# A change to a kernel

A Trainium2 kernel in raw Bass. Each change is traced through the code before it is run; then its result is given, and at the end why.

## The inputs

From the reference program:

~~~python
D_MODEL = 1024
BATCH = 1
SEQ = 256
DEPTH = 2
DEC_BATCH = 1
DEC_SEQ = 32
PAST_LEN = 256
CHUNK = 64
N_AB_LAYERS = (DEPTH + 1) // 2
N_RET_LAYERS = DEPTH // 2
EPS = 1e-6
GLA_HEADS = 4
GLA_DK = 64
GLA_DV = 128
GLA_QK = GLA_HEADS * GLA_DK
A_WIDTH = GLA_HEADS * GLA_DV
GLA_GATE_RANK = 16
GLA_TAU = 16.0
A_COLS = 2 * GLA_QK + A_WIDTH + GLA_GATE_RANK + A_WIDTH
A_SPLITS = [GLA_QK, 2 * GLA_QK, 2 * GLA_QK + A_WIDTH, 2 * GLA_QK + A_WIDTH + GLA_GATE_RANK]
RWKV_HEADS = 8
RWKV_N = 64
B_WIDTH = RWKV_HEADS * RWKV_N
RWKV_DECAY_LORA = 64
RWKV_A_LORA = 64
RWKV_GATE_LORA = 128
RWKV_GN_EPS = 64e-5
B_COLS = 3 * B_WIDTH + RWKV_DECAY_LORA + RWKV_A_LORA + RWKV_GATE_LORA
B_SPLITS = [B_WIDTH, 2 * B_WIDTH, 3 * B_WIDTH, 3 * B_WIDTH + RWKV_DECAY_LORA,
            3 * B_WIDTH + RWKV_DECAY_LORA + RWKV_A_LORA]
RET_HEADS = 4
RET_DK = D_MODEL // RET_HEADS
RET_DV = 2 * D_MODEL // RET_HEADS
RET_QK = RET_HEADS * RET_DK
RET_V = RET_HEADS * RET_DV
D_FF = 2816
~~~

The reference program's inputs, by name, type and shape:

~~~text
x_prompt: float32 [1, 256, 1024]
x_sample: float32 [1, 32, 1024]
state_gla: float32 [1, 1, 4, 64, 128]
state_rwkv: float32 [1, 1, 8, 64, 64]
state_shift: float32 [1, 1, 1, 1792]
state_ret: float32 [1, 1, 4, 256, 512]
norm_mix: float32 [2, 1024]
norm_ffn: float32 [2, 1024]
norm_final: float32 [1024]
ab_w_in: float32 [1, 1024, 3344]
ab_w_out: float32 [1, 1024, 1024]
gla_w_gate2: float32 [1, 16, 256]
gla_b_gate: float32 [1, 256]
gla_norm: float32 [1, 128]
rwkv_mu: float32 [1, 1792]
rwkv_w0: float32 [1, 512]
rwkv_w2: float32 [1, 64, 512]
rwkv_a0: float32 [1, 512]
rwkv_a2: float32 [1, 64, 512]
rwkv_g2: float32 [1, 128, 512]
rwkv_k_k: float32 [1, 512]
rwkv_k_a: float32 [1, 512]
rwkv_r_k: float32 [1, 8, 64]
rwkv_gn_g: float32 [1, 512]
rwkv_gn_b: float32 [1, 512]
ret_w_in: float32 [1, 1024, 6144]
ret_gn_g: float32 [1, 2048]
ret_gn_b: float32 [1, 2048]
ret_w_out: float32 [1, 2048, 1024]
ffn_w1: float32 [1, 1024, 2816]
ffn_w3: float32 [1, 1024, 2816]
ffn_w2: float32 [1, 2816, 1024]
moe_router: float32 [1, 1024, 8]
moe_w1: float32 [1, 8, 1024, 2816]
moe_w3: float32 [1, 8, 1024, 2816]
moe_w2: float32 [1, 8, 2816, 1024]
~~~

## The kernel

This version passes the check below. Parts that the changes do not touch are left out, as marked.

~~~python
from contextlib import ExitStack
import numpy as np
import concourse.bass as bass
from concourse import mybir
from concourse.alu_op_type import AluOpType as ALU
ACT = mybir.ActivationFunctionType
F32 = mybir.dt.float32
I32 = mybir.dt.int32
AX_X = mybir.AxisListType.X
P = 128
D, KD = 1024, 8
TP, TS = 256, 32
T = TP + TS
C = 32
NCH = T // C
GROUPS = [(0, 128), (128, 128), (256, 32)]
# ... lines 17 to 23 left out
RINGX = 11
# ... lines 25 to 35 left out
def const_array():
# ... lines 37 to 61 left out
    last = np.array([255, 127, 31])
# ... lines 63 to 73 left out
VEC = {}
_n = 0
for _name, _w in ROWS:
    if _name == "ret_gn_g":
        _n = P
    VEC[_name] = (_n, _w)
    _n += _w
NVEC = _n
class Tally:
    def __init__(self, sem, name=""):
        self.sem, self.name, self.base, self.k, self.i, self.per = sem, name, 0, 0, None, 0
    def enter(self, i, per):
        self.base, self.k, self.i, self.per = self.base + self.k, 0, i, per
    def leave(self, n):
        assert self.k in (0, self.per), (self.name, self.k, self.per)
        self.base, self.k, self.i = self.base + self.per * n, 0, None
    def value(self, d=0):
        v = self.base + self.k + d
        return v if self.i is None else self.i * self.per + v
    def low(self, d=0):
        return self.base + self.k + d
    def made(self, ins, n=1):
        ins.then_inc(self.sem, n)
        self.k += n
        return ins
    def wait(self, eng, d=0):
        eng.wait_ge(self.sem, self.value(d))
    def next(self, eng, n=1):
        self.k += n
        eng.wait_ge(self.sem, self.value())
    def link(self, eng, ins):
        self.made(ins)
        eng.wait_ge(self.sem, self.value())
SEMAPHORES = """
    unit_used slot_free ret_stored rounds_known squares square_sums normed in_const in_rows vec_turned in_x
    x_copied x_turned first_block in_lora ga_block gate_in gate_blocks lora_in gate_out lora_out lora_mixed
    gla_evac gla_feats gla_scores gla_turned gla_vt gla_kx gla_updates gla_masked gla_states gla_o gla_osq
# ... lines 111 to 123 stand in the diff
RW_PER = dict(unit_used=3, rw_evac=3, rw_ksq=1, rw_ksum=1, rw_state_in=1, rw_state_turned=1, rw_feats=1, rw_turned=3,
              rw_plain=1, rw_state_put=1, rw_tok=3, rw_bkx=3, rw_scores=3, rw_scored=3, rw_q=1, rw_squared=12, rw_power=12,
              rw_grow=12, rw_grown=12, rw_akv=1, rw_x=1, rw_gh=1, rw_ghs=1, rw_mn=3, rw_z=1, rw_yi=1, rw_mns=3, rw_step=8,
              rw_state=9, rw_zs=1, rw_ys=1, rw_final=1, rw_y=1, rw_mean=1, rw_ysq=1, rw_var=1, rw_read=1, rw_kroot=1,
              rw_yis=1, rw_out=1, rw_centred=1, rw_root=1, dve_chain=17)
FFN_PER = dict(unit_used=6, first_block=6, ffn_made=6, ffn_silu=6)
DOWN_PER = dict(unit_used=3)
RET_PER = dict(unit_used=6, first_block=6, ret_done=1, ret_evac=12, ret_vturned=1, ret_rotated=1, ret_kturned=1, ret_scores=1,
               ret_vtok=1, ret_ktok=1, ret_att=1, ret_state_in=16, ret_o=1, ret_states=1, ret_stated_p=1, ret_stated_s=1, ret_osb=1, ret_mean=1,
               ret_osq=1, ret_var=1, ret_centred=1, ret_root=1, ret_buffer=1, dve_chain=5)
X_PER = dict(x_give=1, x_taken=1, x_h=1, x_read=11, slot_free=33, x_y=1, x_added=8, x_out=8, x_silu=11)
def program(nc, a, o):
    with ExitStack() as ctx:
        layer0 = ExitStack()
        def sb(name, shape, where=ctx, dt=F32):
            return where.enter_context(nc.sbuf_tensor(name, shape, dt))
        ps = ctx.enter_context(nc.psum_tensor("ps", [P, 8, 512], F32))
        sem = {}
# ... lines 142 to 145 left out
        ring = sb("ring", [P, RING, KD * 256])
        const = sb("const", [P, const_layout()[1]])
        rows = sb("rows", [P, 2, P])
        vec = sb("vec", [P, NVEC])
        omka = sb("omka", [P, 4])
        xT = sb("xT", [P, KD, T])
        hT = sb("hT", [P, KD, T])
        yT = sb("yT", [P, KD, T])
        rstd = sb("rstd", [P, 2, T])
        w_router = sb("w_router", [P, KD, NEXP])
        def K(name, lo=0, n=None):
            at, w = const_layout()[0][name]
            return const[:, at + lo:at + (w if n is None else lo + n)]
        def V(name, j=0, n=1):
            return vec[:, VEC[name][0] + j:VEC[name][0] + j + n]
        epsb = sb("epsb", [P, 8])
        def eps(e):
            return epsb[:, (EPS, 64e-5, None, 1e-5).index(e):][:, 0:1]
# ... lines 164 to 224 left out
        R = ExitStack()
        yR = sb("yR", [P, 16, T], R)
        rqk = sb("rqk", [P, 4, T], R)
        rvf = sb("rvf", [P, 4, T], R)
        rgf = sb("rgf", [P, 4, T], R)
        rrot = sb("rrot", [P, 4, T], R)
        rrt = sb("rrt", [P, 4, T], R)
        rqs = sb("rqs", [P, 2, TS], R)
        rV = sb("rV", [P, 3, 512], R)
        rK = sb("rK", [P, 3, 256], R)
        ratt = sb("ratt", [P, 416], R)
        ro = sb("ro", [P, 4, T], R)
        rosq = sb("rosq", [P, 4, T], R)
        rS0 = sb("rS0", [P, 2, 512], R)
        rS = sb("rS", [P, 2, 2, 512], R)
# ... lines 240 to 264 left out
        W1, W3, W2, W_RET, W_RETO = (a[n][0].rearrange("(k p) n -> p k n", p=P) for n in ("ffn_w1", "ffn_w3", "ffn_w2", "ret_w_in", "ret_w_out"))
# ... lines 266 to 272 left out
        def _(sp):
            used = Tally(sem["unit_used"], "unit_used")
            unit = [0, None, 0]
            def load(parts):
                sent, i, per = unit
                if sent >= RING or i is not None:
                    need = max(sent - RING + 1, 1)
                    sp.wait_ge(sem["unit_used"], need if i is None else i * per + need)
                slot = sent % RING
                for n, (dst, src) in enumerate(parts):
                    sp.dma_start(dst(slot), src).then_inc(arrived[slot], 16)
                unit[0] += 1
            def columns(w, c0, n, k0=0):
                return [(lambda s: ring[:, s, 0:KD * n].rearrange("p (k n) -> p k n", k=KD), w[:, k0:k0 + KD, bass.ds(c0, n)])]
            load(columns(W_IN, LORA, 256))
            with sp.Fori(0, 2) as i:
                unit[1:] = [i, 6]
                for c in (QA, KA):
                    load(columns(W_IN, i * 128 + c, 128))
                for c in (VA, VA + 128, OGA, OGA + 128):
                    load(columns(W_IN, i * 256 + c, 128))
            unit[:] = [unit[0] + 6, None, 0]
            with sp.Fori(0, 4) as i:
                unit[1:] = [i, 3]
                for c in (RB, KB, VB):
                    load(columns(W_IN, i * 128 + c, 128))
            unit[:] = [unit[0] + 9, None, 0]
            for j in range(4):
                load(columns(W_OUT, 256 * j, 256))
            for j in range(2):
                load(columns(W1, 256 * j, 256))
                load(columns(W3, 256 * j, 256))
            with sp.Fori(0, 3) as i:
                unit[1:] = [i, 18 // 3]
                for q in range(3):
                    load(columns(W1, i * 768 + (512 + 256 * q), 256))
                    load(columns(W3, i * 768 + (512 + 256 * q), 256))
            unit[:] = [unit[0] + 12, None, 0]
            def down(k, half):
                return [(lambda s: ring[:, s, 0:1024].rearrange("p (k n) -> p k n", k=2), W2[:, k, 512 * half:512 * half + 512])]
            for half in range(2):
                load(down(slice(0, 2), half))
                with sp.Fori(0, 3) as i:
                    unit[1:] = [i, 3]
                    for q in range(3):
# ... lines 318 to 333 stand in the diff
            with sp.Fori(0, count_rounds(sp)) as r:
                with sp.Fori(0, NEXP) as e:
                    turn = r * NEXP + e
                    for k in range(33):
                        sp.wait_ge(sem["slot_free"], turn * 33 + (k + 1))
                        if k < 22:
                            w = X3 if k % 2 else X1
                            dst = xring[:, k % RINGX, :].rearrange("p (k n) -> p k n", k=KD)
                            src = w[bass.ds(e, 1), :, :, 256 * (k // 2):256 * (k // 2) + 256][0]
                        else:
                            dst = xring[:, k % RINGX, :].rearrange("p (k n) -> p k n", k=2)
                            src = X2[bass.ds(e, 1), :, 2 * (k - 22):2 * (k - 22) + 2, :][0]
                        sp.dma_start(dst, src).then_inc(x_arrived[k % RINGX], 16)
        @block.tensor
        def _(pe):
            t = {n: Tally(s, n) for n, s in sem.items()}
            unit = [0, None, 0]
            def take():
                k, i, per = unit
                v = 16 * (k // RING + 1)
                pe.wait_ge(arrived[k % RING], v if i is None else i * (16 * per // RING) + v)
                unit[0] += 1
                return k % RING
            def gemm(out, slot, c0, width, rhs, start=True, stop=True, ks=KD, m=P):
                w = ring[:, slot, 0:ks * width].rearrange("p (k n) -> p k n", k=ks)
                for k in range(ks):
                    ins = nc.tensor.matmul(out, w[:, k, c0:c0 + m], rhs[:, k, :], start=start and k == 0, stop=stop and k == ks - 1)
                return ins
            def enter(i, per, units):
                for n, p in per.items():
                    t[n].enter(i, p)
                unit[1:] = [i, units]
            def leave(n, per):
                for name in per:
                    t[name].leave(n)
                unit[0] += (n - 1) * unit[2]
                unit[1:] = [None, 0]
# ... lines 371 to 373 left out
                    ins = nc.tensor.matmul(ps[:, 7, 0:T], K("ones"), yT[:, k, :], start=k == 0, stop=k == KD - 1)
# ... lines 375 to 378 left out
            nc.tensor.transpose(ps[:, 0, 0:99], rows[0:99, 0, :], K("ident")[0:99, 0:99])
# ... lines 380 to 385 left out
                    ins = nc.tensor.transpose(ps[:, 2 + k % 4, g0:g0 + n], xrow[0:n, g, k * P:(k + 1) * P], K("ident")[0:n, 0:n])
# ... lines 387 to 410 left out
            t["lora_out"].wait(pe)
            with pe.Fori(0, 2) as i:
                enter(i, GLA_PER, 6)
                for b in range(6):
                    if b >= 2:
                        t["gla_evac"].wait(pe, b - 1)
# ... lines 417 to 425 left out
                t["gla_evac"].wait(pe)
                for g, (g0, n) in enumerate(GROUPS):
                    for j, src in enumerate((gf[:, 3, g0:g0 + n], gx[:, 2, g0:g0 + n], gx[:, 3, g0:g0 + n])):
                        ins = nc.tensor.transpose(ps[0:n, 4 + g, j * P:(j + 1) * P], src, K("ident"))
# ... lines 430 to 452 left out
                nc.tensor.matmul(ps[:, 3, 0:T], K("ones"), go[:, 0, :], start=True, stop=True)
# ... lines 454 to 456 left out
            with pe.Fori(0, 4) as i:
                enter(i, RW_PER, 3)
                for b in range(3):
                    if b == 2:
                        t["rw_evac"].wait(pe, 1)
# ... lines 462 to 471 left out
                        ins = nc.tensor.transpose(ps[0:n, 5 + g, j * P:(j + 1) * P], src[:, g0:g0 + n], K("ident"))
                    t["rw_turned"].made(ins)
                t["rw_evac"].wait(pe)
# ... lines 475 to 522 left out
                for g, (g0, n) in enumerate(GROUPS):
                    for h in range(2):
                        b, c0 = ((1, 0), (1, 256), (0, 0))[g]
# ... lines 526 to 561 left out
                    ins = nc.tensor.transpose(ps[:, 2 + s2, 0:P], rst[:, slot, :], K("ident"))
# ... lines 563 to 570 left out
            t["shifts_turned"].made(nc.tensor.transpose(ps[0:28, 0, 0:P], shiftb[:, :, :].rearrange("p s j -> p (s j)"), K("ident")))
            t["mixed"].next(pe)
            for j in range(4):
                s = take()
                for c in range(2):
                    b = 2 * j + c
                    if b >= 4:
                        pe.wait_ge(sem["abo_added"], b - 3)
                    ins = gemm(ps[:, 1 + b % 4, 0:T], s, 128 * c, 256, yT)
                    t["unit_used" if c else "first_block"].made(ins)
            pe.wait_ge(sem["abo_added"], 8)
            norm()
            def ffn_up(first):
                for b in range(4):
                    if not first:
                        t["ffn_silu" if b < 2 else "ffn_made"].next(pe)
                    if b % 2 == 0:
                        s = take()
                    t["unit_used" if b % 2 else "first_block"].made(gemm(ps[:, b, 0:T], s, 128 * (b % 2), 256, hT))
            ffn_up(True)
            ffn_up(False)
            with pe.Fori(0, 3) as i:
                enter(i, FFN_PER, 6)
                for q in range(3):
                    ffn_up(False)
            leave(3, FFN_PER)
            def ffn_down(k, half, first, last):
                s = take()
                w = ring[:, s, 0:1024].rearrange("p (k n) -> p k n", k=2)
                for x in range(2):
                    for n in range(4):
                        ins = nc.tensor.matmul(ps[:, 4 - 4 * half + n, 0:T], w[:, x, n * P:(n + 1) * P], gT[:, k + x, :],
                                               start=first and x == 0, stop=last and x == 1)
                t["unit_used"].made(ins)
                return ins
            t["ffn_made"].next(pe, 2)
            for half in range(2):
                ffn_down(0, half, True, False)
                with pe.Fori(0, 3) as i:
                    enter(i, DOWN_PER, 3)
                    for q in range(3):
                        ffn_down(i * 6 + (2 + 2 * q), half, False, False)
                leave(3, DOWN_PER)
# ... lines 614 to 646 stand in the diff
                    c = slice(j * P, (j + 1) * P)
                    nc.tensor.matmul(ps[:, 4 + j, 0:256], rV[:, 0, c], ratt[:, 0:256], start=True, stop=False, skip_group_check=True)
                    nc.tensor.matmul(ps[:, 4 + j, 128:256], rV[:, 1, c], ratt[:, 256:384], start=False, stop=True, skip_group_check=True)
                    nc.tensor.matmul(ps[:, 4 + j, 256:T], rV[0:TS, 2, c], ratt[0:TS, 384:416], start=True, stop=False, skip_group_check=True)
# ... lines 651 to 684 stand in the diff
                for k in range(KD):
                    ins = nc.tensor.matmul(ps[0:n, 0, 8 * g:8 * g + 8], hT[:, k, g0:g0 + n], w_router[:, k, :], start=k == 0, stop=k == KD - 1)
                if g == 0:
                    t["slot_free"].made(ins, RINGX)
            t["logits"].made(ins)
            for g, (g0, n) in enumerate(GROUPS):
                for k in range(KD):
                    ins = nc.tensor.transpose(ps[0:n, 1 + 2 * g + k // 4, (k % 4) * P:(k % 4 + 1) * P], hT[:, k, g0:g0 + n], K("ident"))
            t["frames_turned"].made(ins)
            t["picked"].next(pe)
            for g, (g0, n) in enumerate(GROUPS):
                for g2 in range(g):
                    nc.tensor.matmul(ps[0:n, 7, 8 * g:8 * g + 8], K("ones", 0, n), pick[:, g2, 0:NEXP], start=g2 == 0, stop=False)
                nc.tensor.matmul(ps[0:n, 7, 8 * g:8 * g + 8], K("before", 0, n)[0:n], pick[0:n, g, 0:NEXP], start=g == 0, stop=True)
            for g, (g0, n) in enumerate(GROUPS):
                ins = nc.tensor.matmul(ps[:, 7, 32:40], K("ones")[0:n], pick[0:n, g, 0:NEXP], start=g == 0, stop=g == 2)
            t["placed"].made(ins)
            pe.wait_ge(sem["rounds_known"], 1)
            pe.wait_ge(sem["frames_tok"], 1)
            def gather():
                for k in range(KD):
                    for g, (g0, n) in enumerate(GROUPS):
                        ins = nc.tensor.matmul(ps[:, 4 + k // 4, (k % 4) * CAP:(k % 4 + 1) * CAP], htok[0:n, g, k * P:(k + 1) * P], take_f[0:n, g, :], start=g == 0, stop=g == 2)
                t["x_taken"].made(ins)
            def scatter(k):
                if k >= 2:
                    t["x_added"].next(pe)
                t["x_out"].made(nc.tensor.matmul(ps[:, 4 + k % 2, 0:T], yx[:, k * P:(k + 1) * P], giveT[:, :], start=True, stop=True))
            t["x_give"].next(pe)
            gather()
            n_rounds = count_rounds(pe)
            with pe.Fori(0, n_rounds) as r:
# ... lines 717 to 742 left out
                        ins = nc.tensor.transpose(ps[0:CAP, 2, g0:g0 + n], give_f[0:n, g, :], K("ident", 0, n)[0:n])
# ... lines 744 to 761 left out
            pe.wait_ge(sem["x_ready"], 4)
# ... lines 763 to 765 left out
                    ins = nc.tensor.transpose(ps[0:n, 1 + 2 * g + k // 4, (k % 4) * P:(k % 4 + 1) * P], hT[:, k, g0:g0 + n], K("ident"))
                t["y_turned"].made(ins)
        @block.scalar
        def _(act):
            t = {n: Tally(s, n) for n, s in sem.items()}
            A = nc.scalar.activation
            def enter(i, per):
                for n, p in per.items():
                    t[n].enter(i, p)
            def leave(n, per):
                for name in per:
                    t[name].leave(n)
# ... lines 778 to 781 left out
                t["roots"].made(A(rstd[:, 0, :], ps[:, 7, 0:T], ACT.Sqrt, bias=eps(EPS), scale=1.0 / D))
# ... lines 783 to 790 left out
            act.dma_start(const[:, :], a["const"]).then_inc(sem["in_const"], 16)
            for g in range(2):
                act.dma_start(xrow[:, g, :], a["x_prompt"][0, g * P:(g + 1) * P, :]).then_inc(sem["in_x"], 16)
            act.dma_start(xrow[0:TS, 2, :], a["x_sample"][0]).then_inc(sem["in_x"], 16)
# ... lines 795 to 802 left out
            act.wait_ge(sem["eps_set"], 1)
# ... lines 804 to 807 left out
            act.wait_ge(sem["x_copied"], KD)
            t["squares"].made(A(yT[:, :, :], xT[:, :, :], ACT.Square))
            t["square_sums"].next(act)
            t["roots"].made(A(rstd[:, 0, :], ps[:, 7, 0:T], ACT.Sqrt, bias=eps(EPS), scale=1.0 / D))
# ... lines 812 to 842 left out
            with act.Fori(0, 2) as i:
# ... lines 844 to 850 left out
                t["gla_evac"].wait(act)
# ... lines 852 to 863 left out
            with act.Fori(0, 4) as i:
# ... lines 865 to 893 left out
                t["rw_yis"].made(A(ryi[:, :], ps[:, 6, 0:T], ACT.Copy))
                t["rw_final"].next(act)
                A(rw_out[0:64, i, :, :], ps[0:64, 2:4, 0:64], ACT.Copy)
                t["rw_out"].made(A(rw_out[64:128, i, :, :], ps[64:128, 2:4, 64:P], ACT.Copy))
                t["rw_centred"].next(act)
                t["rw_ysq"].made(A(rt[:, 1, :], rt[:, 0, :], ACT.Square))
                t["rw_var"].next(act)
                t["rw_root"].made(A(rt[:, 2, :], ps[:, 1, 0:T], ACT.Sqrt, bias=eps(64e-5), scale=1.0 / 64))
                t["rw_read"].next(act)
            leave(4, RW_PER)
            t["shifts_turned"].next(act)
            t["shifts_out"].made(A(shifto[:, :], ps[0:28, 0, 0:P], ACT.Copy))
            act.wait_ge(sem["abo_added"], 8)
            norm(1)
            t["first_block"].k += 4
            t["unit_used"].k += 4
            def ffn_up(first):
                for b in range(2):
                    t["unit_used" if b else "first_block"].next(act)
                    if not first:
                        t["ffn_made"].next(act)
                    t["ffn_silu"].made(A(fsil[:, b, :], ps[:, b, 0:T], ACT.Silu))
                t["unit_used"].k += 1
                t["first_block"].k += 1
            ffn_up(True)
            ffn_up(False)
            with act.Fori(0, 3) as i:
                enter(i, FFN_PER)
                for q in range(3):
                    ffn_up(False)
            leave(3, FFN_PER)
# ... lines 925 to 951 stand in the diff
            t["logits_centred"].next(act)
            for g, (g0, n) in enumerate(GROUPS):
                ins = A(prob[0:n, g, :], prob[0:n, g, :], ACT.Exp)
            t["logits_exp"].made(ins)
            t["frames_turned"].next(act)
            for g, (g0, n) in enumerate(GROUPS):
                ins = A(htok[0:n, g, :], ps[0:n, 1 + 2 * g:3 + 2 * g, :].rearrange("p a n -> p (a n)"), ACT.Copy)
            t["frames_tok"].made(ins)
            act.wait_ge(sem["rounds_known"], 1)
            t["slot_free"].k = RINGX
            def keep_frames():
                for x in range(2):
                    ins = A(hx[:, 4 * x:4 * x + 4, :], ps[:, 4 + x, 0:4 * CAP].rearrange("p (k n) -> p k n", k=4), ACT.Copy)
                t["x_h"].made(ins)
            t["x_taken"].next(act)
            keep_frames()
            with act.Fori(0, count_rounds(act)) as r:
                with act.Fori(0, NEXP) as e:
                    enter(r * NEXP + e, X_PER)
                    for j in range(KF // 2):
                        t["slot_free"].next(act)
                        if j >= 2:
                            t["x_read"].next(act)
                        t["x_silu"].made(A(xsil[:, j % 2, :], ps[:, 2 * (j % 2), 0:2 * CAP], ACT.Silu))
                        t["slot_free"].k += 1
                    t["x_read"].k += 2
                    t["x_taken"].next(act)
                    A(giveT[:, :], ps[0:CAP, 2, 0:T], ACT.Copy)
                    keep_frames()
                    t["slot_free"].next(act, 11)
                    A(yx[:, 0:512], ps[0:CAP, 6, :], ACT.Copy)
                    t["x_y"].made(A(yx[:, 512:D], ps[0:CAP, 7, :], ACT.Copy))
            norm(4)
            for g, (g0, n) in enumerate(GROUPS):
# ... lines 986 to 988 left out
                act.wait_ge(sem["y_copied"], g + 1)
                act.dma_start(o[0][0, g0:g0 + n, :] if g < 2 else o[1][0], ytok[0:n, g, :]).then_inc(sem["y_stored"], 16)
            act.wait_ge(sem["y_stored"], 16 * 3)
        @block.vector
        def _(dve):
            t = {n: Tally(s, n) for n, s in sem.items()}
            v = nc.vector
            def enter(i, per):
                for n, p in per.items():
                    t[n].enter(i, p)
            def leave(n, per):
                for name in per:
                    t[name].leave(n)
            def link(ins):
                t["dve_chain"].link(dve, ins)
            def tt(out, x, y, op=ALU.mult):
                return v.tensor_tensor(out, x, y, op)
            def stt(out, x, s, y, op0, op1):
                return v.scalar_tensor_tensor(out=out, in0=x, scalar=s, in1=y, op0=op0, op1=op1)
# ... lines 1008 to 1039 left out
            t["gate_out"].wait(dve)
# ... lines 1041 to 1047 left out
            for j in range(2):
                b = chunks(gz[:, 0, j, :])
                last = b[:, :, C - 1:C].to_broadcast([P, NCH, C])
# ... lines 1051 to 1062 left out
            with dve.Fori(0, 2) as i:
# ... lines 1064 to 1079 left out
                for g, b in ((0, 7), (1, 4), (2, 5)):
                    t["gla_updates"].next(dve)
                    for c in range(GROUPS[g][1] // C):
                        cc = 4 * g + c
                        src, dst = (cc, cc + 1) if cc < 8 else (9, 10)
# ... lines 1085 to 1102 left out
            with dve.Fori(0, 4) as i:
# ... lines 1104 to 1141 left out
                for g, (g0, n) in enumerate(GROUPS):
                    t["rw_scores"].next(dve)
                    mask = K("strict_incl_t")[0:n].rearrange("p (a t) -> p a t", a=2)[:, :, 0:n]
                    for h in range(2):
                        src = ps[0:n, 2 + 2 * g + h, :].rearrange("p (b a t) -> p b a t", b=2, a=2)[:, :, :, 0:n]
                        dst = rsc[0:n, g, h, :, :].rearrange("p b (a t) -> p b a t", a=2)[:, :, :, 0:n]
# ... lines 1148 to 1150 left out
                t["rw_scored"].wait(dve)
# ... lines 1152 to 1154 left out
                t["rw_q"].wait(dve)
                for level in range(1, 5):
# ... lines 1157 to 1160 left out
                    t["rw_grown"].wait(dve)
                for g, (g0, n) in enumerate(GROUPS):
                    nch, c0 = n // C, g0 // C
# ... lines 1164 to 1171 left out
                t["rw_mns"].wait(dve)
# ... lines 1173 to 1188 left out
                t["rw_centred"].wait(dve)
# ... lines 1190 to 1195 left out
                t["rw_read"].made(tt(yT[:, bass.ds(i + 4, 1), :], rt[:, 0:1, :], gv[:, bass.ds(i, 1), :]))
            leave(4, RW_PER)
            t["mixed"].made(v.memset(epsb[:, 4:5], 0.0))
            for b in range(8):
                t["unit_used" if b % 2 else "first_block"].k += 1
                dve.wait_ge(sem["first_block"], 2 + b // 2)
                if b % 2:
                    dve.wait_ge(sem["unit_used"], 1 + 12 + 12 + b // 2 + 1)
                ins = tt(xT[:, b, :], ps[:, 1 + b % 4, 0:T], xT[:, b, :], ALU.add)
                t["abo_added"].made(ins)
            t["x_ready"].made(v.memset(epsb[:, 4:5], 0.0))
            norm(1)
            t["first_block"].k = 1 + 4
            t["unit_used"].k, t["unit_used"].base = 29, 0
            def ffn_up(pair):
                t["first_block"].k += 1
                t["unit_used"].k += 1
                for b in range(2):
                    t["ffn_silu"].next(dve)
                    t["unit_used" if b else "first_block"].next(dve)
                    t["ffn_made"].made(tt(gT[:, bass.ds(pair * 2 + b, 1), :], fsil[:, b:b + 1, :], ps[:, 2 + b:3 + b, 0:T]))
            ffn_up(0)
            ffn_up(1)
            with dve.Fori(0, 3) as i:
                enter(i, FFN_PER)
                for q in range(3):
                    ffn_up(i * 3 + (2 + q))
            leave(3, FFN_PER)
            for half in range(2):
                t["unit_used"].next(dve, 11)
                for n in range(4):
# ... lines 1227 to 1236 stand in the diff
                tmp = rrt[:, :, :].rearrange("p (a b) t -> p a b t", a=2)
                tt(rot[:, :, 0], qk[:, :, 0], cs)
                tt(rot[:, :, 1], qk[:, :, 1], cs)
                tt(tmp[:, :, 0], qk[:, :, 1], sn)
                link(tt(tmp[:, :, 1], qk[:, :, 0], sn))
# ... lines 1242 to 1284 stand in the diff
            t["logits"].next(dve)
            for g, (g0, n) in enumerate(GROUPS):
                ins = v.tensor_reduce(small[0:n, g:g + 1], ps[0:n, 0, 8 * g:8 * g + 8], AX_X, ALU.max)
            link(ins)
            for g, (g0, n) in enumerate(GROUPS):
                ins = v.tensor_scalar(prob[0:n, g, :], ps[0:n, 0, 8 * g:8 * g + 8], small[0:n, g:g + 1], None, ALU.subtract)
            t["logits_centred"].made(ins)
            t["logits_exp"].next(dve)
            for g, (g0, n) in enumerate(GROUPS):
                ins = v.tensor_reduce(small[0:n, 3 + g:4 + g], prob[0:n, g, :], AX_X, ALU.add)
            link(ins)
            for g, (g0, n) in enumerate(GROUPS):
                ins = v.reciprocal(small[0:n, 6 + g:7 + g], small[0:n, 3 + g:4 + g])
            link(ins)
            for g, (g0, n) in enumerate(GROUPS):
                ins = v.tensor_scalar(prob[0:n, g, :], prob[0:n, g, :], small[0:n, 6 + g:7 + g], None, ALU.mult)
# ... lines 1301 to 1314 left out
            for g, (g0, n) in enumerate(GROUPS):
                ins = tt(pick[0:n, g, 0:NEXP], pick[0:n, g, 0:NEXP], gate[0:n, g, :], ALU.add)
                tt(small[0:n, 9 + g:10 + g], top[0:n, g, 0:1], top[0:n, g, 1:2], ALU.add)
            t["picked"].made(v.memset(epsb[:, 4:5], 0.0))
            t["picked"].wait(dve)
# ... lines 1320 to 1334 left out
            t["rounds_known"].wait(dve)
            t["slot_free"].k = RINGX
            def take(e):
                for g, (g0, n) in enumerate(GROUPS):
                    ins = v.tensor_scalar(take_f[0:n, g, :], K("cols", 0, CAP)[0:n], place[0:n, g, bass.ds(e, 1)], pick[0:n, g, bass.ds(e, 1)], ALU.is_equal, ALU.mult)
                return ins
            def add(k):
# ... lines 1342 to 1348 left out
            with dve.Fori(0, n_rounds) as r:
                with dve.Fori(0, NEXP) as e:
                    enter(r * NEXP + e, X_PER)
                    t["x_taken"].wait(dve)
# ... lines 1353 to 1366 left out
                ins.then_inc(sem["places_moved"], 1)
                dve.wait_ge(sem["places_moved"], r + 1)
# ... lines 1369 to 1376 left out
        def _(pool):
# ... lines 1378 to 1380 left out
            pool.wait_ge(sem["shifts_out"], 1)
            for s2, (og, orw, osh) in enumerate(((o[2], o[3], o[4]), (o[6], o[7], o[8]))):
                pool.dma_start(og[0, 0].rearrange("(q h) k v -> (h k) q v", q=2), gla_out[:, :, s2, :]).then_inc(sem["stored"], 16)
                pool.dma_start(orw[0, 0].rearrange("(q h) v k -> (h v) q k", q=4), rw_out[:, :, s2, :]).then_inc(sem["stored"], 16)
                pool.dma_start(osh[0, 0].rearrange("a (j p) -> (a j) p", p=P), shifto[14 * s2:14 * s2 + 14, :]).then_inc(sem["stored"], 16)
            pool.wait_ge(sem["normed"], 3)
            pool.dma_start(rS0[:, :, :], a["state_ret"][0, 0, 0].rearrange("(x k) v -> k x v", x=2)).then_inc(sem["ret_state_in"], 16)
            pool.sem_inc(sem["ret_buffer"], 1)
            def store(i):
                for s2, dst in enumerate((o[5], o[9])):
                    pool.dma_start(dst[0, 0, bass.ds(i, 1)][0].rearrange("(x k) v -> k x v", x=2), rS[:, s2, :, :]).then_inc(sem["ret_stored"], 16)
            with pool.Fori(0, 3) as i:
                pool.wait_ge(sem["ret_stated_p"], i + 1)
                pool.wait_ge(sem["ret_stated_s"], i + 1)
                store(i)
                pool.wait_ge(sem["ret_o"], i + 1)
                pool.dma_start(rS0[:, :, :], a["state_ret"][0, 0, bass.ds(i + 1, 1)][0].rearrange("(x k) v -> k x v", x=2)).then_inc(sem["ret_state_in"], 16)
                pool.wait_ge(sem["ret_stored"], i * 32 + 32)
                pool.sem_inc(sem["ret_buffer"], 1)
            pool.wait_ge(sem["ret_stated_p"], 4)
            pool.wait_ge(sem["ret_stated_s"], 4)
            store(3)
            pool.wait_ge(sem["stored"], 16 * 6)
# ... lines 1404 to 1406 left out
def kernel(**inputs):
# ... lines 1408 to 1411 left out
    for name, value in inputs.items():
        arr = np.ascontiguousarray(value)
        arrays[f"in_{name}"] = arr
        args[name] = nc.dram_tensor(f"in_{name}", arr.shape, F32, kind="ExternalInput").ap()
    arrays["in_const"] = const_array()
    args["const"] = nc.dram_tensor("in_const", arrays["in_const"].shape, F32, kind="ExternalInput").ap()
# ... lines 1418 to 1421 left out
~~~

## The check

Each version is built for the chip and then run in the instruction-level simulator with its race detector on. The run must end, and the outputs must be finite and agree with the reference within bounds. A version can fail by a data race, a semaphore race, a deadlock, NaN or inf, wrong values, a read of memory that it has not written, or a refusal by the build. The simulator fills memory that was never written with NaN and refuses most reads of bytes that still belong to an earlier tile.

## Change 1, to the kernel above

~~~diff
--- before.py
+++ after.py
@@ -111,13 +111,13 @@
     gla_osum gla_read rw_evac rw_ksq rw_ksum rw_state_in rw_state_turned rw_feats rw_turned rw_plain
     rw_state_put rw_tok rw_bkx rw_scores rw_scored rw_q rw_squared rw_power rw_grown rw_grow rw_akv rw_x rw_gh
     rw_ghs rw_mn rw_z rw_yi rw_mns rw_state rw_step rw_zs rw_ys rw_final rw_y rw_mean rw_ysq rw_var rw_read
-    shifts_turned mixed abo_added ffn_silu ffn_made ffn_added ret_done ret_evac ret_vturned ret_rotated
-    ret_kturned ret_scores ret_vtok ret_ktok ret_att ret_state_in ret_o ret_states ret_stated_p ret_stated_s
-    ret_osb ret_mean ret_osq ret_var reto_added logits frames_turned picked placed frames_tok x_taken x_added
-    x_out x_give x_h x_read x_y x_ready y_turned roots eps_set lora_raw lora_shifted act_chain gate_log
+    shifts_turned mixed abo_added ffn_silu ffn_made ffn_added ret_osb ret_mean ret_osq ret_var ret_evac
+    ret_root ret_vturned ret_rotated ret_kturned ret_scores ret_vtok ret_ktok ret_states ret_att ret_state_in
+    ret_o ret_stated_p ret_stated_s reto_added ret_done logits frames_turned picked placed frames_tok x_taken
+    x_added x_out x_give x_h x_read x_y x_ready y_turned roots eps_set lora_raw lora_shifted act_chain gate_log
     gate_sums gate_exps decay_sums decay_exps gla_og gla_root rw_kroot rw_yis rw_out rw_centred rw_root
-    shifts_out ret_buffer ret_centred ret_root logits_centred logits_exp x_silu y_copied y_stored dve_chain
-    places_moved stored
+    shifts_out ret_centred ret_buffer logits_centred logits_exp x_silu y_copied y_stored dve_chain places_moved
+    stored
 """
 GLA_PER = dict(unit_used=6, gla_evac=6, gla_feats=1, gla_scores=1, gla_turned=3, gla_vt=3, gla_kx=3, gla_updates=3,
                gla_masked=1, gla_states=1, gla_o=1, gla_osq=1, gla_osum=1, gla_read=1, gla_og=1, gla_root=1, dve_chain=12)
@@ -318,16 +318,20 @@
                         load(down(bass.ds(i * 6 + (2 + 2 * q), 2), half))
                 unit[:] = [unit[0] + 6, None, 0]
                 load(down(slice(20, 22), half))
-            with sp.Fori(0, 4) as i:
+            def head(h):
+                for c in (0, 1024):
+                    load(columns(W_RET, h(256) + c, 256))
+                for c in (2048, 2304, 4096, 4352):
+                    load(columns(W_RET, h(512) + c, 256))
+            head(lambda w: 0)
+            with sp.Fori(0, 3) as i:
                 unit[1:] = [i, 6]
-                for c in (0, 1024):
-                    load(columns(W_RET, i * 256 + c, 256))
-                for c in (2048, 2304, 4096, 4352):
-                    load(columns(W_RET, i * 512 + c, 256))
-            unit[:] = [unit[0] + 18, None, 0]
-            for j in range(4):
+                head(lambda w: i * w + w)
+            unit[:] = [unit[0] + 12, None, 0]
+            for half in range(2):
                 for kh in range(2):
-                    load(columns(W_RETO, 256 * j, 256, KD * kh))
+                    for j in (2 * half, 2 * half + 1):
+                        load(columns(W_RETO, 256 * j, 256, KD * kh))
             sp.wait_ge(sem["slot_free"], RINGX)
             sp.wait_ge(sem["ret_stored"], 32 * 4)
             sp.wait_ge(sem["rounds_known"], 1)
@@ -614,33 +618,56 @@
                 ffn_down(20, half, False, True)
             pe.wait_ge(sem["ffn_added"], 8)
             norm()
-            with pe.Fori(0, 4) as i:
-                enter(i, RET_PER, 6)
+            def ret_mean():
+                t["ret_osb"].next(pe)
+                for j in range(4):
+                    ins = nc.tensor.matmul(ps[:, 7, 0:T], K("ones"), ro[:, j, :], start=j == 0, stop=j == 3)
+                t["ret_mean"].made(ins)
+            def ret_var():
+                t["ret_osq"].next(pe)
+                for j in range(4):
+                    ins = nc.tensor.matmul(ps[:, 6, 0:T], K("ones"), rosq[:, j, :], start=j == 0, stop=j == 3)
+                t["ret_var"].made(ins)
+            def head(first):
                 for b in range(12):
-                    if b == 0:
-                        t["ret_done"].wait(pe, 1)
-                    if b >= 4:
-                        t["ret_evac"].wait(pe, b - 3)
+                    if b >= 2:
+                        t["ret_evac"].wait(pe, b - 1)
                     if b % 2 == 0:
                         s = take()
-                    t["unit_used" if b % 2 else "first_block"].made(gemm(ps[:, b % 4, 0:T], s, 128 * (b % 2), 256, hT))
-                t["ret_evac"].next(pe, 12)
-                for g, (g0, n) in enumerate(GROUPS):
-                    for j in range(4):
-                        ins = nc.tensor.transpose(ps[0:n, 4 + g, j * P:(j + 1) * P], rvf[:, j, g0:g0 + n], K("ident"))
-                t["ret_vturned"].made(ins)
-                t["ret_rotated"].next(pe)
-                for g, (g0, n) in enumerate(GROUPS):
-                    for j in range(2):
-                        ins = nc.tensor.transpose(ps[0:n, g // 2, (2 * (g % 2) + j) * P:(2 * (g % 2) + j + 1) * P], rrot[:, 2 + j, g0:g0 + n], K("ident"))
-                t["ret_kturned"].made(ins)
-                for out, ks, qs in ((ps[:, 2, 0:256], slice(0, 128), slice(0, 256)), (ps[:, 3, 0:128], slice(128, 256), slice(128, 256)),
-                                    (ps[0:TS, 3, 128:160], slice(TP, T), slice(TP, T))):
-                    for j in range(2):
-                        ins = nc.tensor.matmul(out, rrot[:, 2 + j, ks], rrot[:, j, qs], start=j == 0, stop=j == 1)
-                t["ret_scores"].made(ins)
+                    t["unit_used" if b % 2 else "first_block"].made(gemm(ps[:, b % 2, 0:T], s, 128 * (b % 2), 256, hT))
+                    if b == 1 and not first:
+                        ret_mean()
+                    if b == 3 and not first:
+                        ret_var()
+                    if b == 8:
+                        t["ret_evac"].wait(pe, 8)
+                        if not first:
+                            t["ret_root"].next(pe)
+                        for g, (g0, n) in enumerate(GROUPS):
+                            for j in range(4):
+                                ins = nc.tensor.transpose(ps[0:n, 4 + g, j * P:(j + 1) * P], rvf[:, j, g0:g0 + n], K("ident"))
+                        t["ret_vturned"].made(ins)
+                        t["ret_rotated"].next(pe)
+                        for g, (g0, n) in enumerate(GROUPS):
+                            for j in range(2):
+                                ins = nc.tensor.transpose(ps[0:n, 2 + g // 2, (2 * (g % 2) + j) * P:(2 * (g % 2) + j + 1) * P], rrot[:, 2 + j, g0:g0 + n], K("ident"))
+                        t["ret_kturned"].made(ins)
+                    if b == 9:
+                        for out, ks, qs in ((ps[:, 7, 0:256], slice(0, 128), slice(0, 256)), (ps[:, 7, 256:384], slice(128, 256), slice(128, 256)),
+                                            (ps[0:TS, 7, 384:416], slice(TP, T), slice(TP, T))):
+                            for j in range(2):
+                                ins = nc.tensor.matmul(out, rrot[:, 2 + j, ks], rrot[:, j, qs], start=j == 0, stop=j == 1)
+                        t["ret_scores"].made(ins)
                 t["ret_vtok"].next(pe)
                 t["ret_ktok"].next(pe)
+                for x in range(2):
+                    c = slice(x * P, (x + 1) * P)
+                    nc.tensor.matmul(ps[:, 2 + x, :], rK[:, 0, c], rV[:, 0, :], start=True, stop=False)
+                    nc.tensor.matmul(ps[:, 2 + x, :], rK[:, 1, c], rV[:, 1, :], start=False, stop=True)
+                t["ret_evac"].next(pe, 12)
+                for x in range(2):
+                    ins = nc.tensor.matmul(ps[:, x, :], rK[0:TS, 2, x * P:(x + 1) * P], rV[0:TS, 2, :], start=True, stop=True)
+                t["ret_states"].made(ins)
                 t["ret_att"].next(pe)
                 t["ret_state_in"].next(pe, 16)
                 for j in range(4):
@@ -651,34 +678,28 @@
                     for x in range(2):
                         ins = nc.tensor.matmul(ps[:, 4 + j, 256:T], rS0[:, x, c], rqs[:, x, :], start=False, stop=x == 1, skip_group_check=True)
                 t["ret_o"].made(ins)
-                for x in range(2):
-                    c = slice(x * P, (x + 1) * P)
-                    nc.tensor.matmul(ps[:, x, :], rK[:, 0, c], rV[:, 0, :], start=True, stop=False)
-                    nc.tensor.matmul(ps[:, x, :], rK[:, 1, c], rV[:, 1, :], start=False, stop=True)
-                    ins = nc.tensor.matmul(ps[:, 2 + x, :], rK[0:TS, 2, c], rV[0:TS, 2, :], start=True, stop=True)
-                t["ret_states"].made(ins)
                 t["ret_stated_p"].next(pe)
                 t["ret_stated_s"].next(pe)
-                t["ret_osb"].next(pe)
-                for j in range(4):
-                    ins = nc.tensor.matmul(ps[:, 0, 0:T], K("ones"), ro[:, j, :], start=j == 0, stop=j == 3)
-                t["ret_mean"].made(ins)
-                t["ret_osq"].next(pe)
-                for j in range(4):
-                    ins = nc.tensor.matmul(ps[:, 1, 0:T], K("ones"), rosq[:, j, :], start=j == 0, stop=j == 3)
-                t["ret_var"].made(ins)
-                t["ret_done"].k += 1
-            leave(4, RET_PER)
-            t["ret_done"].wait(pe, 1)
-            for j in range(4):
+            head(True)
+            with pe.Fori(0, 3) as i:
+                enter(i, RET_PER, 6)
+                head(False)
+            leave(3, RET_PER)
+            for half in range(2):
                 for kh in range(2):
-                    s = take()
-                    for c in range(2):
-                        b = 2 * j + c
-                        if b >= 4 and kh == 0:
-                            pe.wait_ge(sem["reto_added"], b - 3)
-                        ins = gemm(ps[:, 3 + b % 4, 0:T], s, 128 * c, 256, yR[:, KD * kh:KD * kh + KD, :], start=kh == 0, stop=kh == 1)
-                        t["unit_used" if c else "first_block"].made(ins)
+                    for j in (2 * half, 2 * half + 1):
+                        s = take()
+                        for c in range(2):
+                            b = 2 * j + c
+                            if b >= 4 and kh == 0:
+                                pe.wait_ge(sem["reto_added"], b - 3)
+                            ins = gemm(ps[:, b % 4, 0:T], s, 128 * c, 256, yR[:, KD * kh:KD * kh + KD, :], start=kh == 0, stop=kh == 1)
+                            t["unit_used" if c else "first_block"].made(ins)
+                        if j == 0 and kh == 0:
+                            ret_mean()
+                        if j == 1 and kh == 0:
+                            ret_var()
+                            t["ret_done"].wait(pe, 4)
             pe.wait_ge(sem["reto_added"], 8)
             norm()
             for g, (g0, n) in enumerate(GROUPS):
@@ -925,27 +946,39 @@
             act.wait_ge(sem["ffn_added"], 8)
             norm(2)
             t["unit_used"].k += 22
-            with act.Fori(0, 4) as i:
-                enter(i, RET_PER)
-                t["ret_done"].wait(act, 1)
+            def ret_squares():
+                t["ret_centred"].next(act)
+                t["ret_osq"].made(A(rosq[:, :, :], ro[:, :, :], ACT.Square))
+            def ret_root():
+                t["ret_var"].next(act)
+                t["ret_root"].made(A(rstd[:, 0, :], ps[:, 6, 0:T], ACT.Sqrt, bias=eps(1e-5), scale=1.0 / 512))
+            def head(first):
                 for b in range(12):
+                    if b == 8 and not first:
+                        t["ret_done"].next(act)
                     t["unit_used" if b % 2 else "first_block"].next(act)
                     dst = (rqk, rvf, rgf)[b // 4][:, b % 4, :]
-                    t["ret_evac"].made(A(dst, ps[:, b % 4, 0:T], ACT.Silu if b >= 8 else ACT.Copy))
-                t["ret_vturned"].next(act)
-                A(rV[:, 0:2, :], ps[:, 4:6, :], ACT.Copy)
-                t["ret_vtok"].made(A(rV[0:TS, 2, :], ps[0:TS, 6, :], ACT.Copy))
+                    t["ret_evac"].made(A(dst, ps[:, b % 2, 0:T], ACT.Silu if b >= 8 else ACT.Copy))
+                    if b == 1 and not first:
+                        ret_squares()
+                    if b == 3 and not first:
+                        ret_root()
+                    if b == 8:
+                        t["ret_vturned"].next(act)
+                        A(rV[:, 0:2, :], ps[:, 4:6, :], ACT.Copy)
+                        t["ret_vtok"].made(A(rV[0:TS, 2, :], ps[0:TS, 6, :], ACT.Copy))
+                t["ret_states"].next(act)
+                t["ret_buffer"].next(act)
+                t["ret_stated_p"].made(A(rS[:, 0, :, :], ps[:, 2:4, :], ACT.Copy))
                 t["ret_o"].next(act)
                 t["ret_osb"].made(A(ro[:, :, :], ps[:, 4:8, 0:T], ACT.Copy))
-                t["ret_states"].next(act)
-                t["ret_buffer"].next(act)
-                t["ret_stated_p"].made(A(rS[:, 0, :, :], ps[:, 0:2, :], ACT.Copy))
-                t["ret_centred"].next(act)
-                t["ret_osq"].made(A(rosq[:, :, :], ro[:, :, :], ACT.Square))
-                t["ret_var"].next(act)
-                t["ret_root"].made(A(rstd[:, 0, :], ps[:, 1, 0:T], ACT.Sqrt, bias=eps(1e-5), scale=1.0 / 512))
-                t["ret_done"].k += 1
-            leave(4, RET_PER)
+            head(True)
+            with act.Fori(0, 3) as i:
+                enter(i, RET_PER)
+                head(False)
+            leave(3, RET_PER)
+            ret_squares()
+            ret_root()
             act.wait_ge(sem["reto_added"], 8)
             norm(3)
             act.wait_ge(sem["ret_stored"], 32 * 4)
@@ -1227,10 +1260,25 @@
                     t["ffn_added"].made(tt(xT[:, 4 * half + n, :], ps[:, 4 - 4 * half + n, 0:T], xT[:, 4 * half + n, :], ALU.add))
             t["x_ready"].made(v.memset(epsb[:, 4:5], 0.0))
             norm(2)
-            t["ret_done"].made(v.memset(epsb[:, 4:5], 0.0))
-            with dve.Fori(0, 4) as i:
-                enter(i, RET_PER)
-                t["ret_evac"].next(dve, 8)
+            def ret_norm(h):
+                t["ret_mean"].next(dve)
+                t["ret_osb"].next(dve)
+                t["ret_centred"].made(stt(ro[:, :, :], ps[:, 7, 0:T].unsqueeze(1).to_broadcast([P, 4, T]), -1.0 / 512, ro[:, :, :], ALU.mult, ALU.add))
+                t["ret_root"].next(dve)
+                link(v.reciprocal(rstd[:, 1, :], rstd[:, 0, :]))
+                t["ret_centred"].wait(dve)
+                link(tt(ro[:, :, :], ro[:, :, :], rstd[:, 1, :].unsqueeze(1).to_broadcast([P, 4, T])))
+                for j in range(4):
+                    ins = v.tensor_scalar(ro[:, j, :], ro[:, j, :], vec[:, bass.ds(h(4, VEC["ret_gn_g"][0] + j), 1)],
+                                          vec[:, bass.ds(h(4, VEC["ret_gn_b"][0] + j), 1)], ALU.mult, ALU.add)
+                link(ins)
+                t["ret_done"].made(tt(yR[:, bass.ds(h(4, 0), 4), :], ro[:, :, :], rgf[:, :, :]))
+            def head(h, last):
+                if last is None:
+                    t["ret_evac"].next(dve, 4)
+                else:
+                    ret_norm(last)
+                    t["ret_evac"].next(dve, 4)
                 cs, sn = (K(x).unsqueeze(1).to_broadcast([P, 2, T]) for x in ("cos", "sin"))
                 qk = rqk[:, :, :].rearrange("p (a b) t -> p a b t", a=2)
                 rot = rrot[:, :, :].rearrange("p (a b) t -> p a b t", a=2)
@@ -1242,43 +1290,37 @@
                 tt(rot[:, :, 0], rot[:, :, 0], tmp[:, :, 0], ALU.subtract)
                 link(tt(rot[:, :, 1], rot[:, :, 1], tmp[:, :, 1], ALU.add))
                 c0 = const_layout()[0]["ret_q"][0]
-                dec = const[:, bass.ds(i * 32 + c0, 32)].unsqueeze(1).to_broadcast([P, 2, TS])
+                dec = const[:, bass.ds(h(32, c0), 32)].unsqueeze(1).to_broadcast([P, 2, TS])
                 t["ret_rotated"].made(tt(rqs[:, :, :], rrot[:, 0:2, TP:T], dec))
-                t["ret_evac"].k += 4
                 t["ret_kturned"].next(dve)
                 c0 = const_layout()[0]["ret_k"][0]
                 for g, (g0, n) in enumerate(GROUPS):
-                    ins = v.tensor_scalar(rK[0:n, g, :], ps[0:n, g // 2, 256 * (g % 2):256 * (g % 2) + 256],
-                                          const[0:n, bass.ds(i + (c0 + 4 * g), 1)], None, ALU.mult)
+                    ins = v.tensor_scalar(rK[0:n, g, :], ps[0:n, 2 + g // 2, 256 * (g % 2):256 * (g % 2) + 256],
+                                          const[0:n, bass.ds(h(1, c0 + 4 * g), 1)], None, ALU.mult)
                 t["ret_ktok"].made(ins)
                 t["ret_scores"].next(dve)
                 c0 = const_layout()[0]["ret_mask"][0]
-                m = [const[:, bass.ds(i * 256 + c0, n)] for n in (256, 128, TS)]
-                tt(ratt[:, 0:256], ps[:, 2, 0:256], m[0])
-                tt(ratt[:, 256:384], ps[:, 3, 0:128], m[1])
-                t["ret_att"].made(tt(ratt[0:TS, 384:416], ps[0:TS, 3, 128:160], const[0:TS, bass.ds(i * 256 + c0, TS)]))
+                m = [const[:, bass.ds(h(256, c0), n)] for n in (256, 128)]
+                tt(ratt[:, 0:256], ps[:, 7, 0:256], m[0])
+                tt(ratt[:, 256:384], ps[:, 7, 256:384], m[1])
+                t["ret_att"].made(tt(ratt[0:TS, 384:416], ps[0:TS, 7, 384:416], const[0:TS, bass.ds(h(256, c0), TS)]))
+                t["ret_evac"].next(dve, 8)
                 t["ret_states"].next(dve)
                 t["ret_buffer"].next(dve)
                 c0 = const_layout()[0]["ret_q"][0]
-                t["ret_stated_s"].made(stt(rS[:, 1, :, :], rS0[:, :, :], const[:, bass.ds(i * 32 + (c0 + 31), 1)], ps[:, 2:4, :], ALU.mult, ALU.add))
-                t["ret_mean"].next(dve)
-                t["ret_osb"].next(dve)
-                t["ret_centred"].made(stt(ro[:, :, :], ps[:, 0, 0:T].unsqueeze(1).to_broadcast([P, 4, T]), -1.0 / 512, ro[:, :, :], ALU.mult, ALU.add))
-                t["ret_root"].next(dve)
-                link(v.reciprocal(rstd[:, 1, :], rstd[:, 0, :]))
-                t["ret_centred"].wait(dve)
-                link(tt(ro[:, :, :], ro[:, :, :], rstd[:, 1, :].unsqueeze(1).to_broadcast([P, 4, T])))
-                for j in range(4):
-                    ins = v.tensor_scalar(ro[:, j, :], ro[:, j, :], vec[:, bass.ds(i * 4 + (VEC["ret_gn_g"][0] + j), 1)],
-                                          vec[:, bass.ds(i * 4 + (VEC["ret_gn_b"][0] + j), 1)], ALU.mult, ALU.add)
-                link(ins)
-                t["ret_evac"].wait(dve)
-                t["ret_done"].made(tt(yR[:, bass.ds(i * 4, 4), :], ro[:, :, :], rgf[:, :, :]))
-            leave(4, RET_PER)
-            for b in range(8):
-                if b % 2 == 0:
-                    t["unit_used"].next(dve, 2)
-                t["reto_added"].made(tt(xT[:, b, :], ps[:, 3 + b % 4, 0:T], xT[:, b, :], ALU.add))
+                t["ret_stated_s"].made(stt(rS[:, 1, :, :], rS0[:, :, :], const[:, bass.ds(h(32, c0 + 31), 1)], ps[:, 0:2, :], ALU.mult, ALU.add))
+            head(lambda w, c: c, None)
+            with dve.Fori(0, 3) as i:
+                enter(i, RET_PER)
+                head(lambda w, c: i * w + (w + c), lambda w, c: i * w + c)
+            leave(3, RET_PER)
+            ret_norm(lambda w, c: 3 * w + c)
+            for half in range(2):
+                t["unit_used"].next(dve, 2)
+                for b in range(4 * half, 4 * half + 4):
+                    if b % 2 == 0:
+                        t["unit_used"].next(dve, 1)
+                    t["reto_added"].made(tt(xT[:, b, :], ps[:, b % 4, 0:T], xT[:, b, :], ALU.add))
             t["x_ready"].made(v.memset(epsb[:, 4:5], 0.0))
             dve.wait_ge(sem["ret_stored"], 32 * 4)
             norm(3)
~~~

### Trace

1. Hunks in order.
- SEMAPHORES: reordered, same names.
- SP: W_RET head 0 peeled, loop of 3, `unit[0] + 12`; W_RETO order half, kh, j.
- PE: `ret_mean` (bank 7) and `ret_var` (bank 6) deferred into the next head; gemms in banks 0/1; V transposes banks 4-6, K transposes banks 2/3 at b == 8; scores bank 7 at b == 9; states banks 2,3 then 0,1.
- PE tail: output gemms in banks `b % 4`, `ret_done` wait 4.
- ACT: `ret_squares`, `ret_root` deferred; `ret_done.next` at b == 8; rS[:,0] from banks 2:4.
- DVE: initial `ret_done` memset removed; `ret_norm` deferred; `ret_evac` 4 then 8; rS[:,1] from banks 0:2; new `unit_used` waits.

2. SP counts. Head 0 sends 6, the loop body 6, plus 12: 24, as the old 6 + 18. PE `leave(3)` adds 2·6, also 24. The value of RING is left out; `sent % RING` in the loop is the same expression on SP and PE. W_RETO nesting is half, kh, j on both.

3. Per-trip tallies against RET_PER. PE: ret_evac 12, ret_root 1, ret_osb/osq/mean/var 1, ret_done 0. ACT: ret_done 1, ret_evac 12. DVE: ret_evac 4 + 8 = 12; dve_chain 3 in `ret_norm` plus 2 = 5; ret_done 1. All are 0 or per, so the `leave` assert holds. PE ret_done: base 0 + 3 after `leave`, and `wait(pe, 4)` computes base + k + d = 3 + 0 + 4 = 7.

4. Who increments ret_done? Only `t["ret_done"].made(tt(yR[...]` in `ret_norm`, called three times in the loop and once after it. The total is 4; the memset that gave the old extra 1 is removed. In the old code `leave(4)` set base 4 and `wait(pe, 1)` asked for 5 = memset + 4, which confirms that d is relative to base. Does `leave` touch PE's ret_done tally with k = 0? `for name in per: t[name].leave(n)` runs over all of RET_PER, which contains `ret_done=1`. `enter` sets base = 0 + 0, per = 1. `leave(3)`: `assert self.k in (0, self.per)` passes with 0, and `self.base + self.per * n` = 3. With i None, `value(4)` returns 7. PE waits `ret_done >= 7` after j == 1, kh == 0, half 0, while the semaphore can never exceed 4.

5. Could another increment reach 7? ACT only calls `next` on ret_done, which waits and does not increment. The pool block printed increments `stored`, `ret_state_in`, `ret_buffer`, `ret_stored`. Every RET line of DVE stands in the diff or in the printed text, and the old counts (5 at the end) leave room for no further producer before that point. After it, DVE waits `unit_used.next(dve, 2)` then `next(dve, 1)`: value U + 3, with U the count after the heads, while PE has made only U + 2 before the blocked wait. DVE stops, ACT stops at `reto_added >= 8`, SP stops once the ring is full or at `slot_free`. PE's wait can never be met if the run gets this far; the remaining steps ask whether anything fails before it.

6. Head 0 entry, old `ret_done.wait(pe, 1)` removed. PE `norm()` precedes; its body is partly left out, and the same `norm()` is followed directly by gemms on hT in `ffn_up(True)`, with `normed` among the semaphores. The deciding wait is unseen. Banks 0/1 were last read by `ffn_added`, closed by `pe.wait_ge(sem["ffn_added"], 8)`.

7. Banks 0/1 rotation. Gemm b waits ret_evac E + b − 1, the ACT copy of b − 2, same bank. For b = 0, 1 of head h ≥ 1 the last reader is DVE `ret_stated_s` on `ps[:, 0:2, :]`; PE ends each head with `ret_stated_s.next(pe)`. Sample states into banks 0/1 follow `ret_evac.next(pe, 12)`. Both are ordered.

8. Deferred norm, trip i = 0 (head 1). `ret_mean` waits ret_osb 1, the ACT read of banks 4:8, then writes bank 7. DVE `ret_norm` waits ret_mean 1, ret_osb 1, centres ro. ACT after b = 1 waits ret_centred 1, squares; PE after b = 3 waits ret_osq 1, writes bank 6; ACT after b = 3 roots; DVE waits ret_root 1. No cycle: PE b = 3 needs evac of b = 1, issued before `ret_squares`; PE b = 4 needs evac of b = 2, behind `ret_squares`, which depends only on ret_mean. DVE reads rgf of head 0: ordered by its `ret_evac.next(dve, 8)` = 12 in head 0. ACT overwrites rgf at b = 8 after ret_done 1. Trip 2 waits 3; all met.

9. rqk, rvf, rrot reuse. ACT writes rqk in head 1 after PE gemm 0, which follows `ret_stated_s`, a later DVE instruction than the rotation reads, and PE waited `ret_rotated` directly. rvf readers are PE transposes signalled by ret_vturned, which ACT waited on. DVE rewrites rrot, rqs after ret_mean, itself behind ret_osb and ret_o.

10. b == 8 and 9. V transposes into 4-6 follow ret_evac E + 8 and ret_root (reader of bank 6). K transposes into 2/3: last reader `ret_stated_p`, waited. Scores into bank 7: last reader ret_centred, before ret_rotated on DVE, which PE waited. The three score groups in bank 7 run one after another; the Trainium skill, PSUM page, states that a first matmul clears bits and not data, so finished groups keep their values. 416 columns fit the bank. ACT reads banks 4-6 while PE writes 1 and 7: different banks. States into 2/3 wait ret_ktok; the output matmuls into 4-7 wait ret_vtok and ret_att. ACT writes ro after ret_o; its last reader ret_done was waited at b = 8.

11. DVE `stt` reads rS0 while pool reloads it only after ret_stated_s and ret_o of the same head. rS rewrite waits ret_buffer: 1 for head 0, i + 2 after the store. Ordered.

12. Tail before the block. Gemms b = 0..3, kh = 0, read yR[0:8] (heads 0, 1), written before ret_done 2, which precedes later DVE signals PE waited on. Banks 0-3 were freed by both ret_stated waits. `ret_mean` waits ret_osb 4, `ret_var` ret_osq 4; ACT and DVE complete them and ret_done reaches 4. Indices h(4, 0) = 12..15 fit yR.

13. Weighing. No race or bad read was found in the printed lines ahead of the tail; the unseen `norm()` body is the only open point there. The wait for ret_done >= 7 against four increments blocks PE on every schedule. The forecast is a deadlock at `t["ret_done"].wait(pe, 4)`.

Verdict before the run: it deadlocks (chance of passing: 3 in 100).

### Result

The version failed with a data race.

~~~text
RaceCondition: Single-core race (core 0)
READ(rS0) without proper synchronization with prior op WRITE(rS0) that updates ret_state_in to 16, but this READ only waited on ret_state_in >= 0. The prior op is SDMA packets on SWDGE queue 0 (qPoolDynamic) engines 0,1,2,3,4,5,6,7,8,9,10,11,12,13,14,15 (#6 on engine 0).
Prior Instruction I-5124 :  PL DMACopy wait:S[normed]>=3 out=[dt.float32@rS0_set:[[1024, 128], [512, 2], [1, 512]]] in=[dt.float32@in_state_ret_set:[[512, 128], [65536, 2], [1, 512]]] queue=qPoolDynamic mode=Copy oob_is_err=True cce_op=AluOpType.bypass single_packet=False ant_dge_precooked=False  update:S[ret_state_in]+=16
Current Instruction I-4568 : DVE TensorScalarPtr wait:S[ret_buffer]>=1 out=[dt.float32@rS_set+1024:[[2048, 128], [1, 1024]]] in=[dt.float32@rS0_set:[[1024, 128], [1, 1024]], dt.float32@const_set+3023:[[3376, 128], [1, 1]], dt.float32@ps_set:[[4096, 128], [1, 1024]]] op0=AluOpType.mult reverse0=False op1=AluOpType.add reverse1=False apply_transpose=False is_tensor_scalar_addr=False is_scalar_tensor_tensor=True is_tensor_tensor_scan=False negate_second_output=False  update:S[ret_stated_s]++1
~~~

## Trying a fix

The DVE `stt` making `ret_stated_s` reads `rS0`; the message says it waited only for `ret_state_in` >= 0, not the DMA's 16. Formerly `ret_states` followed PE's `ret_state_in.next(pe, 16)`; the change moved it ahead, so it orders no load, and the first `ret_buffer` increment follows only the DMA's issue. DVE needs its own 16 per head; waiting on `ret_o` would also serve, but would tie the states to the output matmuls.

Two count slips share the peeling. PE's tally has base 3, so `wait(pe, 4)` asks for 7 of four increments, as step 4 found; d must be 1. DVE's `leave(3)` adds 18 to `unit_used` whereas the heads make 24, so its tail waits are six short; head 0 must add six.

~~~diff
--- before.py
+++ after.py
@@ -700,5 +700,5 @@
                         if j == 1 and kh == 0:
                             ret_var()
-                            t["ret_done"].wait(pe, 4)
+                            t["ret_done"].wait(pe, 1)
             pe.wait_ge(sem["reto_added"], 8)
             norm()
@@ -1308,7 +1308,9 @@
                 t["ret_states"].next(dve)
                 t["ret_buffer"].next(dve)
+                t["ret_state_in"].next(dve, 16)
                 c0 = const_layout()[0]["ret_q"][0]
                 t["ret_stated_s"].made(stt(rS[:, 1, :, :], rS0[:, :, :], const[:, bass.ds(h(32, c0 + 31), 1)], ps[:, 0:2, :], ALU.mult, ALU.add))
             head(lambda w, c: c, None)
+            t["unit_used"].k += 6
             with dve.Fori(0, 3) as i:
                 enter(i, RET_PER)
~~~

DVE now waits 16, 32, 48 and 64, matching `ret_state_in=16`, and the pool issues each next load only after `ret_stated_s`, so neither a cycle nor an uncounted racing increment arises. PE waits for `ret_done` 4, which the last `ret_norm` supplies. DVE's tail waits become U + 2, U + 3 and U + 4 in half 0, U + 6, U + 7 and U + 8 in half 1. The remaining risk is a hidden hazard at head 0 through left-out `norm` lines; a pass is more likely. Chance of passing: 86 in 100.

The patched version passed the check.

The pass shows the three edits together; none was tested alone, and the patched version was not run on a chip. It cures the missing wait on the load and keeps the deferred norm and the earlier state matmuls. The new wait gives up nothing that the program may use, since `stt` needs the loaded `rS0`. The count edits mend PE's `ret_done` and DVE's `unit_used`; the printed lines show no further place.

## Why change 1 failed

The rule comes from the Trainium skill, "DMA: Bandwidth & Descriptors": a DMA's data has landed only once its semaphore has the full increment of 16. Before the change the output matmuls, which read `rS0` after PE's wait for the load, stood ahead of the state matmuls, so any consumer of their signal was behind the load too.

The race hid two faults of counts. A wait made through a tally asks for the tally's count plus its own step, and that sum must be the count that the awaited event brings. On DVE the sum for `unit_used` was too low: `leave(3, RET_PER)` counts loop trips and leaves a peeled head to be counted by hand. On PE the sum for `ret_done` was too high: `wait(pe, 4)` gave the full count of 4 as a step on top of the base of 3, so this slip is not an uncounted head.

A chip is exposed too: a late load gives stale `rS0` and a wrong stored state, though twelve projection blocks between issue and read may often hide it (not run).

The trace in hindsight. Step 11 went wrong: "DVE `stt` reads rS0 while pool reloads it only after ret_stated_s and ret_o of the same head", closed with "Ordered." It checked the reload after the read and took the load before the read for granted. Step 13's "No race or bad read was found" inherits this.

Step 4 holds. That blocked wait lies later than the race and was not reached by the failing run.

Step 5's "value U + 3" is false, and so is "DVE stops". Step 3 skipped DVE's `unit_used`, which gains 18 against PE's 24, so the waits before the adds run from U − 4 to U + 2, all met once PE has made U + 2. On a chip, with PE blocked before kh == 1, DVE's eight adds would take half-finished sums from banks 0 to 3 and bring `reto_added` to 8, so "ACT stops at `reto_added >= 8`" is false there too (recounted, not run).

To carry over. When a signal is moved earlier on one engine, list the waits that used to precede it there and check every consumer that relied on them, including reads of DMA-loaded buffers. When a loop trip is peeled, recount each engine's tally of every semaphore it waits on afterwards.
